# A change to a kernel

A Trainium2 kernel in raw Bass. Each change is traced through the code before it is run; then its result is given, and at the end why.

## The inputs

From the reference program:

~~~python
D_MODEL = 1024
BATCH = 1
SEQ = 512
DEPTH = 1
MIX_DIM = D_MODEL
RWKV_HEADS = 8
RWKV_HEAD_DIM = 64
RWKV_DIM = RWKV_HEADS * RWKV_HEAD_DIM
LORA_W = 64
LORA_A = 64
LORA_G = 128
DIFF_HEADS = 4
DIFF_HEAD_DIM = 64
DIFF_DIM = DIFF_HEADS * 2 * DIFF_HEAD_DIM
RWKV_COLS = 3 * RWKV_DIM + LORA_W + LORA_A + LORA_G
DIFF_COLS = 3 * DIFF_DIM
IN_COLS = RWKV_COLS + DIFF_COLS
Q_BLOCK = 128
D_FF = 2816
CONV_WIDTH = 3
DECAY_SCALE = math.exp(-0.5)
RWKV_LN_EPS = 64e-5
NORM_EPS = 1e-6
SUBLN_EPS = 1e-5
NEG_INF = -1e30
D_CONV = D_MODEL // 2
D_POOL = D_MODEL // 2
D_SC = D_MODEL // 2
CONV_A_K = 31
SC_K = 3
POOL_WINDOWS = (2, 4, 8, 16)
N_POOL_GROUPS = len(POOL_WINDOWS)
POOL_GROUP_DIM = D_POOL // N_POOL_GROUPS
POOL_OUT_DIM = D_MODEL // N_POOL_GROUPS
MAX_WINDOW = max(POOL_WINDOWS)
N_BRANCH = 3
PROJ_SPLITS = (D_CONV, 2 * D_CONV, 2 * D_CONV + D_POOL, 2 * D_CONV + D_POOL + D_SC,
               2 * D_CONV + D_POOL + 2 * D_SC, 2 * D_CONV + D_POOL + 3 * D_SC)
def setup_inputs(seed=0):
    out = dict(first_inputs(seed))
    for name, value in second_inputs(seed + 1).items():
        if name != "x":
            out[name + "_2"] = value
    return out
def setup_inputs(seed=0):
    import zlib
    import numpy as np
    out = dict(_drawn_inputs(seed))
    spreads = {}
    factors = {'k_k': 6.963,
     'ln_x_b': 4.177,
     'lambda_q1': 5.401,
     'conv_b': 2.723,
     'norm_mix_g_2': 3.634,
     'conv_a_b_2': 21.926,
     'ln_a_g_2': 34.076,
     'ln_a_b_2': 30.727,
     'pool_scale_2': 7.391,
     'norm_x_g_2': 8.0,
     'norm_mem_g_2': 8.0,
     'norm_ffn_g_2': 4.288,
     'b_rg_2': 29.867,
     'b_re_2': 49.485,
     'norm_f_g_2': 7.901}
    for name, (base, spread) in spreads.items():
        noise = np.random.default_rng([zlib.crc32(name.encode()), seed]).standard_normal(out[name].shape)
        drawn = base * np.exp(spread * noise) if base else spread * noise
        out[name] = __import__('jax').numpy.asarray(drawn.astype(out[name].dtype))
    for name, factor in factors.items():
        out[name] = (out[name] * factor).astype(out[name].dtype)
    return out
~~~

## The kernel

This version passes the check below. Parts that the changes do not touch are left out, as marked.

~~~python
import math
from contextlib import ExitStack
import concourse.bass as bass
from concourse import mybir
F32 = mybir.dt.float32
F32R = mybir.dt.float32r
ALU = mybir.AluOpType
ACT = mybir.ActivationFunctionType
AX = mybir.AxisListType
P = 128
D = 1024
S = 512
# ... lines 13 to 48 left out
CCOLS = [("ident", P), ("ones", P), ("blk", P), ("eps", 8), ("alibi", S), ("mask_nr", 2 * HD), ("mask_lv", LEVELS * HD),
         ("reset", S), ("spare", S), ("id64", HD), ("invcnt", 4 * POOL_PAD), ("rank", 4),
# ... lines 51 to 67 left out
def build(nc, xT, memT, wstream, params, consts, lora, poolw, normf, out):
    with ExitStack() as ctx:
# ... lines 70 to 160 left out
        YD = [nc.dram_tensor(f"YD{h}", (4, 4, P, S), F32, kind="Internal").ap() for h in range(2)]
# ... lines 162 to 173 left out
        most = at("most", [2], ar + 57 * KB + 384)
# ... lines 175 to 207 left out
        def cs(name, a=0, b=None):
            o, w = CO[name]
            return cst[:, o + a:o + (w if b is None else b)]
        def pr(name, a, b=None):
            o, _ = PO[name]
            return par[:, o + a:o + (a + 1 if b is None else b)]
        ident, ones, blk = cs("ident"), cs("ones"), cs("blk")
        loaded = [sem(f"loaded{i}") for i in range(RING)]
        in_x, in_xb, in_mem = sem("in_x"), sem("in_xb"), sem("in_mem")
        in_par, in_rest = sem("in_par"), sem("in_rest")
        hi_done, split_done = sem("hi_done"), sem("split_done")
        acc_ready, evac, ev_used = sem("acc_ready"), sem("evac"), sem("ev_used")
        sq_ready, sq_used = sem("sq_ready"), sem("sq_used")
        st_sum, sd_ready, rs_ready, rb_ready = sem("st_sum"), sem("sd_ready"), sem("rs_ready"), sem("rb_ready")
        xn_ready, x_ready = sem("xn_ready"), sem("x_ready")
        dchain, achain = sem("dchain"), sem("achain")
        names = ("lam_dot lora_act at_sc at_mx at_e at_p at_t at_te at_o at_sq at_ss at_sd at_done rk_up rk_upg "
                 "rk_sig rk_g rk_kk rk_cum rk_ksq rk_kss rk_kmx rk_ksd rk_exp rk_hat rk_bsum rk_bonus rk_tok "
                 "rk_toke rk_nr rk_ak rk_q rk_qm rk_t rk_tm rk_tt rk_tte rk_x rk_xe rk_wu rk_wue rk_z rk_zs rk_gh "
                 "rk_gs rk_hs rk_s rk_st rk_y rk_ys rk_y1 rk_mu rk_d rk_dsq rk_var op_n op_hi la_rr la_sp rk_sd "
                 "rk_vr rk_vs rk_kr rk_ks at_rr at_sp rk_done mixed gelu_done hid_ready acc_added ch_ready la_in "
                 "la_mu la_d la_sq la_sum la_var la_sd la_y la_act ac_ready p_mm mg_ready mem_ready xs_sc xs_mx "
                 "xs_e xs_p xs_t xs_te xs_o xs_hi xs_done rt_lg rt_sub rt_exp final_ready stored fchain f_tok "
                 "f_toke f_mask f_count f_flag f_g f_idx f_tx f_xh f_xl f_silu f_hid f_ht f_hh f_hl f_y f_ye "
                 "xf_ready fs_ready y_out0 y_out1 in_row0 in_row1 in_row2 in_row3 rx_hi rx_lo rx_g f_w").split()
        s = {n: sem(n) for n in names}
        def in_beats(main, side, pairs=4):
            for ct in range(pairs):
                for beat in BEATS:
                    if beat in main:
                        main[beat](ct)
                    for name in SIDE.get(beat, ()):
                        if name in side:
                            side[name](ct + 1)
                        elif name[:-1] in side and name[-1].isdigit():
                            side[name[:-1]](TT * ct + int(name[-1]))
                        elif "head_" + name in side:
                            side["head_" + name](ct)
        def g_bank(k, banks):
            return 2 + k % 2 if banks == 2 else k % 4
        def merged(m):
            return (MGa if m < 4 else MGb)[:, m % 4, :]
        def x_bank(u):
            return (mb[:, 0, 0:N_MEM], mb[:, 1, 0:N_MEM], acc[:, 2, 0:N_MEM])[u % 3]
        def bank(hh, x):
            return (mb if hh else acc)[:, x if hh else 2 + x, :]
        def turn_bank(hh):
            return acc[:, 1 - hh, 0:TT * HD]
        def hp(c):
            return slice(HD * c, HD * c + HD)
        block = ctx.enter_context(nc.Block())
        @block.sync
        def _(sp):
            first = CO["alibi"][0]
            sp.dma_start(XT[:, 0:4, :], xT[:, 0:4, :]).then_inc(in_x, 16)
            sp.dma_start(XT[:, 4:8, :], xT[:, 4:8, :]).then_inc(in_xb, 16)
            sp.dma_start(cst[:, 0:first], consts[:, 0:first]).then_inc(in_par, 16)
            sp.dma_start(par[:, :], params).then_inc(in_par, 16)
            for n in range(RING):
                sp.dma_start(raw[:, n, :], wstream[n]).then_inc(loaded[n], 16)
            sp.dma_start(cst[:, first:], consts[:, first:]).then_inc(in_rest, 16)
            sp.dma_start(lor[:, :, :], lora).then_inc(in_rest, 16)
            sp.dma_start(pw[:, :, :], poolw).then_inc(in_rest, 16)
            def load(n, slot, used=None):
                sp.wait_ge(acc_ready, TILES_TO[n - RING] if used is None else used)
                src = wstream[n] if isinstance(n, int) else wstream[bass.ds(n, 1)].rearrange("a p n -> p (a n)")
                sp.dma_start(raw[:, slot, :], src).then_inc(loaded[slot], 16)
            def load_range(a, b):
                assert (b - a) % RING == 0
                tiles = TILES_TO[a] - TILES_TO[a - RING]
                assert all(TILES_TO[n] - TILES_TO[n - RING] == tiles for n in range(a, b - RING))
                with sp.Fori(0, (b - a) // RING) as i:
                    for j in range(RING):
                        load(i * RING + (a + j), (a + j) % RING, i * tiles + TILES_TO[a + j - RING])
            load_range(RING, 12)
            load(12, 0)
            sp.wait_ge(s["rk_done"], 3)
            load(13, 1)
            sp.wait_ge(s["rk_y"], 4)
            load(14, 2)
            load(15, 3)
            sp.wait_ge(s["rk_done"], 4)
            sp.dma_start(XT[:, :, :], xT).then_inc(in_xb, 16)
            load_range(16, 64)
            for n in range(64, 78):
                load(n, n % RING)
            sp.wait_ge(s["p_mm"], KT)
            sp.dma_start(MT[:, :, :], memT).then_inc(in_mem, 16)
            sp.dma_start(NF[:, :], normf).then_inc(in_rest, 16)
            for n in range(78, 86):
                load(n, n % RING)
            load_range(86, 102)
            load(102, 2)
            for t in range(TT):
                sp.wait_ge(s["f_toke"], 2 * t + 2)
                sp.dma_start(XD[t * P:(t + 1) * P, :], HN[:, t, :]).then_inc(s["stored"], 16)
            load_range(103, 147)
            for t in range(TT):
                sp.wait_ge(s["final_ready"], t + 1)
                sp.dma_start(out[t * P:(t + 1) * P, :], XTK[:, t, :]).then_inc(s["stored"], 16)
            sp.wait_ge(s["stored"], 32 * TT)
        @block.gpsimd
        def _(pool):
            for n in POOL_LOW:
                slot = n % RING
                pool.wait_ge(hi_done, n + 1)
                if n:
                    pool.wait_ge(split_done, n)
                nc.gpsimd.tensor_tensor(wl[:, slot].rearrange("p a b c -> p (a b c)"), raw[:, slot, :],
                                        wh[:, slot].rearrange("p a b c -> p (a b c)").bitcast(F32),
                                        ALU.subtract).then_inc(split_done, 1)
            pool.wait_ge(s["stored"], 16 * TT)
            for g in range(4):
                for e in range(4):
                    pool.wait_ge(s["f_idx"], 4 * g + e + 1)
                    if g:
                        pool.wait_ge(s["f_tx"], 4 * (g - 1) + e + 1)
                    at_row = bass.IndirectOffsetOnAxis(rows_in[:, 4 * g + e:4 * g + e + 1], 0)
                    nc.gpsimd.indirect_dma_start(XSL[:, e, :], None, XD, at_row).then_inc(s[f"in_row{e}"], 16)
            pool.wait_ge(s["f_idx"], 17)
            for h in range(2):
                pool.wait_ge(s[f"y_out{h}"], 16 * 5)
                for t in range(TT):
                    if h:
                        pool.wait_ge(s["f_w"], t + 1)
                    for x in range(2):
                        at_row = bass.IndirectOffsetOnAxis(rows_out[:, x, t:t + 1], 0)
                        nc.gpsimd.indirect_dma_start(YG[x][:, t, :], None, YD[h].rearrange("g e p d -> (g e p) d"),
                                                     at_row).then_inc(s[f"in_row{t}"], 16)
        @block.tensor
        def _(pe):
            mm = nc.tensor.matmul
            def mm3(out_, a, b, start, stop):
                mm(out_, a[0], b[0], start=start, stop=False)
                mm(out_, a[0], b[1], start=False, stop=False)
                return mm(out_, a[1], b[0], start=False, stop=stop)
            def begin_block(n, t, tiles=2):
                pe.wait_ge(split_done, n + 1)
                for j in range(tiles):
                    if not isinstance(t, int) or t + j >= 4:
                        pe.wait_ge(evac, t + (j - 3))
            def block_tiles(n, t, slot, bank, xs=(XH, XL), kt=KT, ns=S, need=None):
                begin_block(n, t)
                for k in range(kt):
                    if need is not None:
                        pe.wait_ge(need[0], need[1] + k)
                    for j in range(2):
                        last = mm3(acc[:, (bank + j) % 4, 0:ns], (wh[:, slot, k, j, :], wl[:, slot, k, j, :]),
                                   (xs[0][:, k, 0:ns], xs[1][:, k, 0:ns]), k == 0, k == kt - 1)
                        if k == kt - 1:
                            last.then_inc(acc_ready, 1)
            def stage_blocks(name, count, need, xs=(XH, XL), ns=S, start=0):
                for b in range(start, start + count):
                    n, t = B0[name] + b, T0[name] + 2 * b
                    block_tiles(n, t, n % RING, t % 4, xs, ns=ns, need=need if b == start else None)
            def token_tiles(n, t, xs, lots):
                begin_block(n, t)
                for j, toks in enumerate(lots):
                    for c, tok in enumerate(toks):
                        for k in range(KT):
                            last = mm3(acc[:, (t + j) % 4, c * 256:(c + 1) * 256],
                                       (xs[0][:, k, tok * P:(tok + 1) * P], xs[1][:, k, tok * P:(tok + 1) * P]),
                                       (wh[:, n % RING, k].rearrange("p a b -> p (a b)"),
                                        wl[:, n % RING, k].rearrange("p a b -> p (a b)")), k == 0, k == KT - 1)
                    last.then_inc(acc_ready, 1)
            def norm_sums(r, nt=TT):
                pe.wait_ge(sq_used, KT * (r + 1))
                for t in range(nt):
                    last = mm(mb[:, 0, t:t + 1], sqa[:, t * P:(t + 1) * P], ones[:, 0:1], start=True, stop=True)
                last.then_inc(st_sum, 1)
            def norm_spread(r, nt=TT):
                pe.wait_ge(rs_ready, r + 1)
                for t in range(nt):
                    last = mm(mb[:, 1, t * P:(t + 1) * P], rs[:, t:t + 1].to_broadcast([P, P]), ident,
                              start=True, stop=True)
                last.then_inc(rb_ready, 1)
            def norm(r):
                if r in SUMMED:
                    pe.wait_ge(evac, {2: T0["ffn"], 4: T0["mix"]}[r])
                    for m in range(KT):
                        pe.wait_ge(sq_ready, KT * r + m + 1)
                        for t in range(TT):
                            last = mm(acc[:, t, 0:1], sq[:, m % 2, t * P:(t + 1) * P], ones[:, 0:1],
                                      start=(m == 0), stop=(m == KT - 1))
                        last.then_inc(sq_used, 1)
                else:
                    norm_sums(r)
                norm_spread(r)
            pe.wait_ge(in_par, 32)
            norm(0)
            stage_blocks("in", 11, (xn_ready, 1))
            for b in (11, 12):
                token_tiles(B0["in"] + b, T0["in"] + 2 * b, (XH, XL), ((0, 1), (2, 3)))
            def scores(u):
                h, i = divmod(u, TT)
                if u == 0:
                    pe.wait_ge(evac, 26)
# ... lines 405 to 429 left out
            def head_spread(h):
                pe.wait_ge(s["at_rr"], h + 1)
                for t in range(TT):
                    last = mm(mb[:, 2, t * P:(t + 1) * P], hn[:, t:t + 1].to_broadcast([P, P]), ident,
# ... lines 434 to 440 left out
            def pair_spread(dst, src):
                for t in range(TT):
                    for hh in range(2):
                        last = mm(dst[HD * hh:HD * hh + HD, t * P:(t + 1) * P],
                                  src[:, t, hh:hh + 1].to_broadcast([P, HD]), ident, start=True, stop=True)
                return last
            def up(ct):
                if ct == 0:
                    pe.wait_ge(evac, 26)
                    pe.wait_ge(in_rest, 48)
# ... lines 451 to 659 left out
            for b in range(4):
# ... lines 661 to 671 left out
                elif b == 2:
                    pe.wait_ge(s["la_rr"], 1)
                    for y in range(TT):
                        last = mm(mb[:, 1, y * P:(y + 1) * P], hn[:, y:y + 1].to_broadcast([P, P]), ident,
# ... lines 676 to 739 left out
            def spread_gate(i, e):
# ... lines 741 to 744 left out
                for t in range(TT):
                    last = mm(mb[:, 2 + e % 2, t * P:(t + 1) * P], gcur[:, t, e:e + 1].to_broadcast([P, P]), ident,
# ... lines 747 to 856 left out
        def _(act):
            actv = nc.scalar.activation
            chain_n = [0]
            def link(ins):
                chain_n[0] += 1
                ins.then_inc(achain, 1)
                act.wait_ge(achain, chain_n[0])
# ... lines 864 to 890 left out
            def norm_root(r, nt=TT, preload=True):
                if preload:
                    actv(sml[:, 60:61], cs("eps", 0, 1), ACT.Sqrt)
# ... lines 894 to 899 left out
                actv(sd[:, 0:nt], sums, ACT.Sqrt, bias=cs("eps", 0, 1), scale=1.0 / D).then_inc(sd_ready, 1)
# ... lines 901 to 953 left out
            def head_root(h):
                act.wait_ge(s["at_ss"], h + 1)
                actv(hn, mb[:, 2, 0:TT], ACT.Sqrt, bias=cs("eps", 1, 2), scale=1.0 / P).then_inc(s["at_sd"], 1)
# ... lines 957 to 1014 left out
            def var(ct):
                act.wait_ge(s["rk_var"], ct + 1)
                actv(vn, acc[:, 2, 0:2 * TT].rearrange("p (t h) -> p t h", h=2), ACT.Sqrt, bias=cs("eps", 2, 3),
# ... lines 1018 to 1089 left out
            for b in range(4):
# ... lines 1091 to 1101 left out
                elif b == 1:
                    actv(sml[:, 60:61], cs("eps", 0, 1), ACT.Sqrt)
                    act.wait_ge(s["la_var"], 1)
                    actv(hn, mb[:, 1, 0:TT], ACT.Sqrt, bias=cs("eps", 0, 1),
# ... lines 1106 to 1151 left out
                    actv(XRH[:, m, :], XT[:, m, :], ACT.Copy).then_inc(s["rx_hi"], 1)
                    square(56 + m, XT[:, m, :])
            def x_gained(b):
                for m in (2 * b, 2 * b + 1):
                    actv(XTG[:, m, :], XT[:, m, :], ACT.Copy, scale=pr("norm_ffn", m)).then_inc(s["rx_g"], 1)
            def x_turned(u):
                h, i = divmod(u, TT)
                act.wait_ge(s["xs_t"], u + 1)
                if i == 0 and h:
                    act.wait_ge(s["xs_o"], 2 * h)
                actv(PTx[:, :, i * P:(i + 1) * P], mb[:, 2 + u % 2, 0:2 * P].rearrange("p (a b) -> p a b", a=2),
                     ACT.Copy).then_inc(s["xs_te"], 1)
            x_exp(0)
            for u in range(4 * TT):
                if u + 1 < 4 * TT:
                    x_exp(u + 1)
                x_turned(u)
                if u % TT == TT - 1:
                    h = u // TT
                    for v in range(2):
                        act.wait_ge(s["xs_o"], 2 * h + v + 1)
                        actv(XH[:, 2 * h + v, :], acc[:, v, :], ACT.Copy).then_inc(s["xs_hi"], 1)
            for b in range(4):
                ahead(B0["xo"] + b)
                for m in (2 * b, 2 * b + 1):
                    take_s(T0["xo"] + m, E0["xo"] + m)
                if b:
                    x_parts(b - 1)
                    x_gained(b - 1)
            x_parts(3)
            actv(sml[:, 60:61], cs("eps", 0, 1), ACT.Sqrt)
            act.wait_ge(s["rt_lg"], 1)
            actv(LGT[:, :], mb[:, 2, :], ACT.Copy).then_inc(s["rt_exp"], 1)
            norm_root(7, preload=False)
            x_gained(3)
            actv(sml[:, 61:62], cs("eps", 0, 1), ACT.Exp)
            def slots_upper(i, e):
                act.wait_ge(s["f_tx"], i * 4 + (e + 1))
                for h in range(2):
                    actv(XH[:, 4 * h:4 * h + 4, e * P:(e + 1) * P], acc[:, 2 + h, :].rearrange("p (k c) -> p k c", k=4),
                         ACT.Copy).then_inc(s["f_xh"], 1)
            def gathered(i, last=False):
                n0, t0 = B0["moe"], T0["moe"]
                def next_block(b):
                    if last:
                        ahead(n0 + 36 + b)
                    else:
                        ahead(n0 + b, i)
                def hidden_upper(b):
                    act.wait_ge(s["f_ht"], i * 8 + (b + 1))
                    actv(GHH[:, b, :], mb[:, 2 + b % 2, 0:P], ACT.Copy).then_inc(s["f_hh"], 1)
                for b in range(8):
                    act.wait_ge(acc_ready, i * 24 + (t0 + 2 * b + 2))
                    actv(tmp[:, b % 2, 0:P], acc[:, b % 2, 0:P], ACT.Silu).then_inc(s["f_silu"], 1)
                    if b:
                        hidden_upper(b - 1)
                    next_block(b + 1)
                    if b % 2 and not last:
                        slots_upper(i + 1, b // 2)
                    elif b % 2:
                        if b == 1:
                            act.wait_ge(s["stored"], 16 * TT)
                        for h in range(2):
                            act.wait_ge(s["f_tok"], 8 + b + h)
                            actv(XTK[:, b // 2, 512 * h:512 * h + 512], acc[:, 2 + h, :],
                                 ACT.Copy).then_inc(s["f_toke"], 1)
                hidden_upper(7)
                if last:
                    actv(sml[:, 63:64], cs("eps", 0, 1), ACT.Sqrt)
                for b in range(4):
                    h, c = b // 2, slice(256 * (b % 2), 256 * (b % 2) + 256)
                    if b:
                        next_block(8 + b)
                    if b % 2 == 0:
                        act.wait_ge(s[f"y_out{h}"], i * 16 + 16)
                    act.wait_ge(s["f_y"], i * 4 + (b + 1))
                    actv(YB[:, h, 0:2, c], mb[:, 2 * (b % 2), :].rearrange("p (e c) -> p e c", e=2),
                         ACT.Copy).then_inc(s["f_ye"], 1)
                    act.wait_ge(acc_ready, i * 24 + (t0 + 16 + 2 * b + 2))
                    actv(YB[:, h, 2:4, c], mb[:, 2 * (b % 2) + 1, :].rearrange("p (e c) -> p e c", e=2),
                         ACT.Copy).then_inc(s["f_ye"], 1)
                    if b % 2:
                        act.wait_ge(s["f_ye"], i * 8 + (2 * b + 3))
                        dst = YD[h][i] if isinstance(i, int) else \
                            YD[h][bass.ds(i, 1)].rearrange("a e p d -> (a e) p d")
                        act.dma_start(dst.rearrange("e p d -> p e d"), YB[:, h]).then_inc(s[f"y_out{h}"], 16)
                    if b == 3:
                        next_block(12)
            for x in range(2):
                a, e = ((1, 2), (11, 12))[x]
                act.wait_ge(s["rt_sub"], 1 + x)
                actv(rt[:, e, :], rt[:, a, :], ACT.Exp).then_inc(s["rt_exp"], 1)
                for q in range(3 * x, 3 + 5 * x):
                    t, half = q // 2, q % 2
                    if q == 0:
                        act.wait_ge(rs_ready, 8)
                    act.wait_ge(s["f_tok"], q + 1)
                    actv(HN[:, t, 512 * half:512 * half + 512], mb[:, 2 + q % 2, :], ACT.Copy,
                         scale=rs[:, t:t + 1]).then_inc(s["f_toke"], 1)
            act.wait_ge(s["f_flag"], 1)
            crowded = act.value_load(flag[0:1, 0:1])
            def row_sums(first, per):
                for t in range(TT):
                    act.wait_ge(s["xf_ready"], first + per * (t + 1))
                    link(actv(sq[:, :, :].rearrange("p a b -> p (a b)"), XTK[:, t, :], ACT.Square,
                              accum_out=fss[:, t:t + 1]))
                    link(actv(fsd[:, t:t + 1], fss[:, t:t + 1], ACT.Sqrt, bias=cs("eps", 0, 1), scale=1.0 / D))
                    act.nop().then_inc(s["fs_ready"], 1)
            chained = chain_n[0]
            with act.If(crowded > 0):
                for k in range(KT):
                    operand_upper(7, k)
                with act.Fori(0, 3) as i:
                    group("moe", i, 8)
                group("moe", 3, 8)
                actv(sml[:, 63:64], cs("eps", 0, 1), ACT.Sqrt)
                for q in range(8):
                    t, half = q // 2, q % 2
                    act.wait_ge(s["f_tok"], q + 9)
                    actv(XTK[:, t, 512 * half:512 * half + 512], acc[:, 2 + q % 2, :],
                         ACT.Copy).then_inc(s["xf_ready"], 1)
                row_sums(0, 2)
            chain_n[0] = chained
            with act.Else():
                ahead(B0["moe"])
                act.nop().then_inc(s["f_ye"], 1)
                act.nop().then_inc(s["y_out0"], 16)
                act.nop().then_inc(s["y_out1"], 16)
                actv(sml[:, 62:63], cs("eps", 0, 1), ACT.Silu)
                for e in range(4):
                    slots_upper(0, e)
                with act.Fori(0, 3) as i:
                    gathered(i)
                gathered(3, last=True)
                row_sums(0, 1)
        @block.vector
        def _(dve):
            v = nc.vector
            state = {"sem": dchain, "base": 0, "n": 0}
            def link(ins):
                state["n"] += 1
                ins.then_inc(state["sem"], 1)
                dve.wait_ge(state["sem"], state["base"] + state["n"])
            def loop(count, per, body):
                b, n = state["base"], state["n"]
                with dve.Fori(0, count) as i:
                    state["base"], state["n"] = i * per + (b + n), 0
                    body(i)
                    assert state["n"] == per, state["n"]
                state["base"], state["n"] = b, n + count * per
            def add_squares(q, w=S):
                dve.wait_ge(sq_ready, q + 1)
                if q % KT == 0:
                    v.tensor_copy(sqa[:, 0:w], sq[:, q % 2, 0:w]).then_inc(sq_used, 1)
                else:
                    dve.wait_ge(sq_used, q)
                    v.tensor_tensor(sqa[:, 0:w], sqa[:, 0:w], sq[:, q % 2, 0:w], ALU.add).then_inc(sq_used, 1)
            def norm_recip(r, nt=TT):
                dve.wait_ge(sd_ready, r + 1)
                v.reciprocal(rs[:, 0:nt], sd[:, 0:nt]).then_inc(rs_ready, 1)
            def split(src, hi, lo, done):
                link(v.tensor_copy(hi, src))
                v.tensor_tensor(lo, src, hi.bitcast(F32), ALU.subtract).then_inc(done, 1)
            def operand(r, gname):
                dve.wait_ge(rb_ready, r + 1)
                if r:
                    dve.wait_ge(xn_ready, OPERANDS[r])
                for k in range(KT + 1):
                    if k < KT:
                        if k >= 2:
                            dve.wait_ge(xn_ready, OPERANDS[r] + k - 1)
                        v.scalar_tensor_tensor(out=tmp[:, k % 2, :], in0=XT[:, k, :], scalar=pr(gname, k),
                                               in1=mb[:, 1, :], op0=ALU.mult, op1=ALU.mult).then_inc(s["op_n"], 1)
                    if k:
                        dve.wait_ge(s["op_hi"], OPERANDS[r] + k)
                        v.tensor_tensor(XL[:, k - 1, :], tmp[:, (k - 1) % 2, :], XH[:, k - 1, :].bitcast(F32),
                                        ALU.subtract).then_inc(xn_ready, 1)
            def residual(r, gname):
                dve.wait_ge(rb_ready, r + 1)
                for m in range(KT):
                    link(v.scalar_tensor_tensor(out=tmp[:, m % 2, :], in0=Fo[:, m, :], scalar=pr(gname, m),
                                                in1=mb[:, 1, :], op0=ALU.mult, op1=ALU.mult))
                    v.tensor_tensor(XT[:, m, :], XT[:, m, :], tmp[:, m % 2, :], ALU.add).then_inc(x_ready, 1)
            def low(n, i=0):
                dve.wait_ge(hi_done, i * 12 + (n + 1))
                if n - 1 in POOL_LOW:
                    dve.wait_ge(split_done, n)
                slot = n % RING
                v.tensor_tensor(wl[:, slot].rearrange("p a b c -> p (a b c)"), raw[:, slot, :],
                                wh[:, slot].rearrange("p a b c -> p (a b c)").bitcast(F32),
                                ALU.subtract).then_inc(split_done, 1)
            lowered = [3]
            def lows(n):
                while lowered[0] <= n:
                    low(lowered[0])
                    lowered[0] += 1
            link(v.memset(ev[:, :, 0:2], 0.0))
            for k in range(KT):
                add_squares(k)
            norm_recip(0)
            dve.wait_ge(in_par, 32)
            operand(0, "ln_attn_pre")
            dsts = [LO[:, :], GLO[:, :]] + [K[:, c, :] for c in range(4)] + [R[:, c, :] for c in range(4)] \
# ... lines 1355 to 1363 left out
            dve.wait_ge(in_rest, 48)
# ... lines 1365 to 1376 left out
            def att_max(u):
# ... lines 1378 to 1383 left out
                for c in range(2):
                    link(v.scalar_tensor_tensor(out=SC[:, u % 2, c, 0:w], in0=cs("alibi", S - w, S), scalar=slope,
# ... lines 1386 to 1405 left out
            def decay(ct):
                if ct < 4:
# ... lines 1408 to 1411 left out
                    link(v.tensor_tensor_scan(W[:, 2, :], cs("reset"), W[:, 0, :], 0.0, ALU.mult, ALU.add))
# ... lines 1413 to 1418 left out
            def pc_of(ct):
                a = Wt[ct % 2][:, 6, :].rearrange("p (c j) -> p c j", c=NCH)
                return a[:, :, HD - 1:HD].to_broadcast([P, NCH, HD])
# ... lines 1422 to 1465 left out
            def masked(dst, hh, x):
                mask = cs("mask_nr").unsqueeze(1).to_broadcast([P, TT, P])
# ... lines 1468 to 1471 left out
            def lv(l):
                return cs("mask_lv", l * HD, (l + 1) * HD).unsqueeze(1).to_broadcast([P, TT, HD])
            def nr(ct):
                for hh in range(2):
# ... lines 1476 to 1479 left out
                    v.tensor_tensor(Tm[:, hh], Qm[:, hh], cs("id64").unsqueeze(1).to_broadcast([P, TT, HD]),
# ... lines 1481 to 1496 left out
            def gh(ct):
                GT, ST, HS = GTt[ct % 2], STt[ct % 2], HSt[ct % 2]
                link(v.tensor_tensor(GT[:, :, :], cs("id64").unsqueeze(1).to_broadcast([P, NCH, HD]), pc_of(ct),
# ... lines 1500 to 1574 left out
            def group(name, i, hidden, last=False):
# ... lines 1576 to 1614 left out
                for m in range(KT):
# ... lines 1616 to 1618 left out
                    v.nop().then_inc(ev_used, 1)
# ... lines 1620 to 1625 left out
                    if last:
                        v.nop().then_inc(s["acc_added"] if name == "ffn" else x_ready, 1)
# ... lines 1628 to 1686 left out
            for g in range(4):
# ... lines 1688 to 1699 left out
                link(v.tensor_tensor(tmp[:, 0, 0:POOL_PAD], cur[:, POOL_PAD:2 * POOL_PAD],
                                     cs("invcnt", g * POOL_PAD, (g + 1) * POOL_PAD), ALU.mult))
# ... lines 1702 to 1756 left out
            def add_tile(name, m):
                dve.wait_ge(evac, T0[name] + m + 1)
                link(v.tensor_tensor(XT[:, m, :], XT[:, m, :], ev[:, (E0[name] + m) % 4, 2:S + 2], ALU.add))
                v.nop().then_inc(ev_used, 1)
                v.nop().then_inc(x_ready, 1)
# ... lines 1762 to 1818 left out
            for m in range(KT):
                add_tile("xo", m)
                if m == 0:
                    link(v.tensor_copy(uptor[:, :], cs("upto")))
                    link(v.tensor_copy(onesr[:, :], ones))
                    link(v.tensor_copy(tokr[:, :, :], cs("token").rearrange("p (t x) -> p t x", t=TT)))
# ... lines 1825 to 1835 left out
            def route():
                r = lambda j: rt[:, j, :].rearrange("p (t c) -> p t c", t=TT)
                red = lambda j: rt[:, j, 0:TT]
                wide = lambda j: rt[:, j, 0:TT].unsqueeze(2).to_broadcast([P, TT, 4])
                rank = cs("rank").unsqueeze(1).to_broadcast([P, TT, 4])
# ... lines 1841 to 1855 left out
                link(v.tensor_tensor(lg[:, :, :], acc[:, :, 0:20], rs.unsqueeze(2).to_broadcast([P, TT, 20]), ALU.mult))
                link(v.tensor_tensor(lg[:, :, :], lg[:, :, :],
                                     pr("b_router", 0, 20).unsqueeze(1).to_broadcast([P, TT, 20]), ALU.add))
# ... lines 1859 to 1862 left out
                for t in range(TT):
                    link(v.tensor_tensor(rt3[:, t], lg[:, t, 4:20].rearrange("p (g e) -> p g e", g=4),
                                         rt[:, 5, 4 * t:4 * t + 4].unsqueeze(2).to_broadcast([P, 4, 4]), ALU.mult))
# ... lines 1866 to 1876 left out
                v.tensor_tensor(chosen[:, :, :, :], r(6).unsqueeze(1).to_broadcast([P, 4, TT, 4]),
                                r(5).rearrange("p t g -> p g t").unsqueeze(3).to_broadcast([P, 4, TT, 4]),
                                ALU.mult).then_inc(s["f_mask"], 1)
                dve.wait_ge(s["f_mask"], 1)
                link(v.tensor_tensor(r(6), r(6), r(12), ALU.mult))
                link(v.tensor_tensor(r(6), r(6), wide(20), ALU.mult))
                link(v.tensor_tensor(wtwo[:, 0, :], red(14), red(20), ALU.mult))
                link(v.tensor_tensor(wtwo[:, 1, :], red(17), red(20), ALU.mult))
                for g in range(4):
                    link(v.tensor_tensor(gateg[:, g], r(6), r(5)[:, :, g:g + 1].to_broadcast([P, TT, 4]), ALU.mult))
            def place(g):
                link(v.tensor_copy(pcur[:, :, :], posn[:, g]))
                for e in range(5):
                    if e < 4:
                        v.tensor_tensor(G1[:, :, e, :], cs("count").unsqueeze(1).to_broadcast([P, TT, P]),
                                        pcur[:, :, e:e + 1].to_broadcast([P, TT, P]),
                                        ALU.is_equal).then_inc(s["f_g"], 1)
                    if e:
                        dve.wait_ge(s["f_count"], 4 * g + e + 1)
                        n = 4 * g + e - 1
                        v.tensor_copy(rows_in[:, n:n + 1], mb[:, (e - 1) % 2, 2 * n:2 * n + 1]).then_inc(s["f_idx"], 1)
            def find_slots():
                r = lambda j: rt[:, j, :].rearrange("p (t c) -> p t c", t=TT)
                by_e = rt3[:, :, :, :].rearrange("p t g e -> p g t e")
                base = cs("base").rearrange("p (g e) -> p g e", g=4).unsqueeze(2).to_broadcast([P, 4, TT, 4])
                link(v.tensor_tensor(by_e, posn[:, :, :, :], base, ALU.add))
                link(v.tensor_tensor(by_e, by_e, r(5).rearrange("p t g -> p g t").unsqueeze(3).to_broadcast([P, 4, TT, 4]),
                                     ALU.mult))
                link(v.tensor_reduce(r(7), rt3[:, :, :, :].rearrange("p t g e -> p t e g"), AX.X, ALU.add))
                for x, hot in enumerate((15, 18)):
                    link(v.tensor_tensor(r(8), r(7), r(hot), ALU.mult))
                    link(v.tensor_reduce(slot_of[:, x, :], r(8), AX.X, ALU.add))
                v.tensor_copy(rows_out[:, :, :], slot_of[:, :, :]).then_inc(s["f_idx"], 1)
            def slots_lower(i, e):
                for h in range(2):
                    dve.wait_ge(s["f_xh"], i * 8 + (2 * e + h + 1))
                    dst = slice(4 * h, 4 * h + 4), slice(e * P, (e + 1) * P)
                    v.tensor_tensor(XL[:, dst[0], dst[1]], acc[:, 2 + h, :].rearrange("p (k c) -> p k c", k=4),
                                    XH[:, dst[0], dst[1]].bitcast(F32), ALU.subtract).then_inc(s["f_xl"], 1)
            def gathered(i, last=False):
                def hidden_lower(b):
                    dve.wait_ge(s["f_hh"], i * 8 + (b + 1))
                    v.tensor_tensor(GHL[:, b, :], mb[:, 2 + b % 2, 0:P], GHH[:, b, :].bitcast(F32),
                                    ALU.subtract).then_inc(s["f_hl"], 1)
                for b in range(8):
                    dve.wait_ge(s["f_silu"], i * 8 + (b + 1))
                    v.tensor_tensor(tmp[:, b % 2, P:2 * P], acc[:, b % 2, P:2 * P], tmp[:, b % 2, 0:P],
                                    ALU.mult).then_inc(s["f_hid"], 1)
                    low_moe(b + 3, i)
                    if b:
                        hidden_lower(b - 1)
                    if b % 2 and not last:
                        slots_lower(i + 1, b // 2)
                low_moe(11, i)
                hidden_lower(7)
                for b in range(3):
                    low_moe(12 + b, i)
            def weighted(h, t):
                dve.wait_ge(s[f"in_row{t}"], 32 * h + 96)
                c = slice(h * S, (h + 1) * S)
                for x in range(2):
                    ins = v.scalar_tensor_tensor(out=XTK[:, t, c], in0=YG[x][:, t, :], scalar=wtwo[:, x, t:t + 1],
                                                 in1=XTK[:, t, c], op0=ALU.mult, op1=ALU.add)
                    if x == 0:
                        link(ins)
                ins.then_inc(s["xf_ready" if h else "f_w"], 1)
            def final(t):
                dve.wait_ge(s["fs_ready"], t + 1)
                link(v.reciprocal(fsd[:, t:t + 1], fsd[:, t:t + 1]))
                v.scalar_tensor_tensor(out=XTK[:, t, :], in0=XTK[:, t, :], scalar=fsd[:, t:t + 1], in1=NF[:, :],
                                       op0=ALU.mult, op1=ALU.mult).then_inc(s["final_ready"], 1)
            norm_recip(7)
            route()
            dve.wait_ge(s["f_count"], 1)
# ... lines 1951 to 1957 stand in the diff
            dve.wait_ge(in_rest, 64)
            with dve.If(crowded > 0):
                dve.wait_ge(s["stored"], 16 * TT)
                v.nop().then_inc(s["f_idx"], 17)
                for g in range(4):
                    for e in range(4):
                        dve.wait_ge(s[f"in_row{e}"], 16 * g + 16)
                    if g < 3:
                        v.nop().then_inc(s["f_tx"], 4)
                v.nop().then_inc(s["y_out0"], 16 * 5)
                v.nop().then_inc(s["y_out1"], 16 * 5)
                for h in range(2):
                    for t in range(TT):
                        dve.wait_ge(s[f"in_row{t}"], 32 * h + 96)
                    if h == 0:
                        v.nop().then_inc(s["f_w"], TT)
                operand(7, "norm_ffn")
                loop(3, 16 + 8, lambda i: group("moe", i, 8))
                group("moe", 3, 8, last=True)
                for t in range(TT):
                    final(t)
            with dve.Else():
                before = dict(state)
                state.update(sem=s["fchain"], base=0, n=0)
                place(0)
                place(1)
                find_slots()
                for e in range(4):
                    slots_lower(0, e)
                    if e < 2:
                        place(2 + e)
                loop(3, 0, gathered)
                gathered(3, last=True)
                for t in range(TT):
                    weighted(0, t)
                for t in range(TT):
                    weighted(1, t)
                    if t:
                        final(t - 1)
                final(TT - 1)
                state.update(before)
def pack(inputs):
    import numpy as np
    g = {n: np.asarray(a) for n, a in inputs.items()}
    W = {n: g[n][0] for n in ("w_in", "w_out", "w_up", "w_down", "w_in_2", "w_a_out_2", "w_c_out_2", "w_o_2",
                              "w_xq_2", "w_xkv_2", "w_xo_2", "w_e_gate_2", "w_e_up_2", "w_e_down_2")}
    def tile(w, c):
        t = w[:, c:c + P].reshape(-1, P, P).transpose(1, 0, 2)
        if t.shape[1] < KT:
            t = np.concatenate([t, np.zeros((P, KT - t.shape[1], P), t.dtype)], axis=1)
        return t
    tiles = []
    order = [12 * P, 13 * P] + [c * P for c in (4, 5, 6, 7, 0, 1, 2, 3, 8, 9, 10, 11)] \
        + [c * P for c in range(14, 26)]
    tiles += [tile(W["w_in"], c) for c in order]
    tiles += [tile(W["w_out"], m * P) for m in range(KT)]
    for a, b in ((0, 8), (8, 16), (16, 22)):
        for h in range(a, b):
            tiles += [tile(W["w_up"], h * P), tile(W["w_up"], D_FF + h * P)]
        tiles += [tile(W["w_down"][a * P:b * P], m * P) for m in range(KT)]
    w2 = W["w_in_2"]
    for c in range(4):
        tiles += [tile(w2, c * P), tile(w2, 512 + c * P)]
    for c in range(4):
        tiles += [tile(w2, o + c * P) for o in (2560, 1536, 2048)]
    tiles += [tile(w2, 1024 + c * P) for c in range(4)]
    def pair(w, m):
        return np.concatenate([tile(w, m * P)[:, :4], tile(w, (m + 1) * P)[:, :4]], axis=1)
    for q in range(2):
        tiles += [pair(W["w_c_out_2"], 4 * q), pair(W["w_c_out_2"], 4 * q + 2)]
        for m in range(4 * q, 4 * q + 4):
            tiles += [tile(w2, 3072 + x * D + m * P) for x in (2, 1)]
    tiles += [tile(w2, 3072 + m * P) for m in range(KT)]
    tiles += [pair(W["w_a_out_2"], m) for m in range(0, KT, 2)]
    tiles += [tile(W["w_o_2"], m * P) for m in range(KT)]
    tiles += [tile(W["w_xkv_2"], m * P) for m in range(2 * KT)]
    tiles += [tile(W["w_xq_2"], m * P) for m in range(KT)]
    tiles += [tile(W["w_xo_2"], m * P) for m in range(KT)]
    down = W["w_e_down_2"].reshape(-1, D)
    for q in range(4):
        for e in range(4 * q, 4 * q + 4):
            for c in range(2):
                tiles += [tile(W["w_e_gate_2"][e], c * P), tile(W["w_e_up_2"][e], c * P)]
        tiles += [tile(down[q * D:(q + 1) * D], m * P) for m in range(KT)]
    ws = np.stack(tiles).reshape(NBLK, 2, P, KT, P).transpose(0, 2, 3, 1, 4)
    ws = np.ascontiguousarray(ws).reshape(NBLK, P, BLK)
# ... lines 2044 to 2079 left out
def constants():
# ... lines 2081 to 2088 left out
    tab = {
        "ident": i == j, "ones": np.ones((P, P)), "blk": same, "alibi": np.where(c <= i, c - i, -1e30),
        "mask_nr": np.concatenate([ih < jh, ih <= jh], axis=1), "spare": np.zeros((P, S)),
# ... lines 2092 to 2110 left out
~~~

## The check

Each version is built for the chip and then run in the instruction-level simulator with its race detector on. The run must end, and the outputs must be finite and agree with the reference within bounds. A version can fail by a data race, a semaphore race, a deadlock, NaN or inf, wrong values, a read of memory that it has not written, or a refusal by the build. The simulator fills memory that was never written with NaN and refuses most reads of bytes that still belong to an earlier tile. The race detector takes semaphore waits and drains, with what follows from them, as order. Queue order serves between TensorE's matmuls and transposes, except in the row-tile case below; on another engine it does not order a compute instruction's write after an earlier compute instruction's read, whatever the distance. It also counts as data races, when nothing orders them, two engines on one PSUM bank and 32-partition quadrant, reads included; two matmuls from different row tiles of one tiling mode into one bank and quadrant; and two Pool instructions in which different Q7 cores both read or both write the same 16 partitions, the cores being counted from each operand's start partition. A wait on an engine's compute instruction covers its earlier compute instructions. Most reads of SBUF or PSUM bytes last written under another tensor's name are refused, padding included.

## Change 1, to the kernel above

~~~diff
--- before.py
+++ after.py
@@ -1951,7 +1951,7 @@
             v.tensor_tensor(posn[:, :, :, :], mb[:, 0, 0:TT * 16].rearrange("p (t g e) -> p g t e", t=TT, g=4),
                             chosen[:, :, :, :].bitcast(F32), ALU.mult)
             link(v.tensor_reduce(most[:, 0:1], mb[:, 0, TT * 16:TT * 16 + 16], AX.X, ALU.max))
-            link(v.tensor_scalar(most[:, 1:2], most[:, 0:1], P + 0.5, None, ALU.is_gt))
+            link(v.tensor_scalar(most[:, 1:2], most[:, 0:1], 0.5, None, ALU.is_gt))
             v.tensor_copy(flag[:, :], most[:, 1:2]).then_inc(s["f_flag"], 1)
             dve.wait_ge(s["f_flag"], 1)
             crowded = dve.value_load(flag[0:1, 0:1])
~~~

### Trace

1. The diff has one hunk. In the vector block, `most[:, 1:2]` is now `most[:, 0:1] > 0.5` instead of `> P + 0.5`. It touches `most` (SBUF, 2 columns), and through it `flag` and the branch value `crowded`. Shapes, banks and increments stay as they were.

2. Legality. The instruction is the same `tensor_scalar` with a different fp32 immediate. `most[:, 0:1]` is written by the linked `tensor_reduce` just before. `flag` is copied with `.then_inc(s["f_flag"], 1)`, and both printed readers wait for 1. Nothing new arises there.

3. Value. `most[:, 0:1]` is the max over 16 columns of `mb[:, 0, 64:80]`, which appear to be the per-expert counts; the matmuls that write them are left out. With 512 tokens over 16 experts the largest count is at least 32. The old test was true only above 128; the new one is always true. So `act.If(crowded > 0)` and `dve.If(crowded > 0)` are taken and both Else bodies are skipped.

4. Do the values stay right? The taken branch runs `operand(7, "norm_ffn")`, then `group("moe", i, 8)` for i=0,1,2 and once for 3: 4 groups of 4 experts, 2 hidden tiles each, hence 8. That is the dense form over all 16 experts with gates `gateg`, which `route()` writes before the branch. It has no slot limit, so no token is dropped. The interior of `group` is left out.

5. Does the Pool queue hang, being outside any If? It waits for `stored >= 64`, which SP supplies from `f_toke` 2, 4, 6, 8; scalar makes 3 copies for x=0 and 5 for x=1, total 8. It then wants `f_idx` 1..16 and later 17; the vector `nop` adds 17.

6. Row gathers. At g=0, `in_row{e}` rises to 16 and the vector waits for 16, then adds 4 to `f_tx`. At g=1 Pool needs `f_tx` 1..4, met. At g=3 it needs 9..12, and three additions gave 12. The last vector wait is 64 on each of the four semaphores. Every increment is waited for before the next on that semaphore, so XSL rewrites are ordered.

7. Output gathers. `y_out0` and `y_out1` get 80 each and Pool wants `16 * 5 = 80`. For h=0, two gathers per t bring `in_row{t}` from 64 to 96; the vector waits for 96. Then `f_w` gets 4 and h=1 brings 128, with a wait for 128. Both gathers must finish for each wait. All drain before `operand(7)` starts, so no late gather can meet the dense path's buffers.

8. Which bytes do these gathers read? XD is written by SP under `stored`. `rows_in` and `rows_out` are written in `place` and `find_slots`, both in the skipped Else, and the printed writer of YD is scalar's Else. Could indices be unwritten, and YD rows be NaN? The printed lines show no earlier fill; fills could stand in the left-out stretches, such as those beside `uptor` and `onesr`. The YG data has no printed arithmetic consumer in this branch. This stays open and is the main danger.

9. Scalar side. `operand_upper(7, k)` follows the vector's `op_n`, which follows the drain. After the groups, q=0..7 wait for `f_tok` 9..16, eight having been used before. They write XTK and add 8 to `xf_ready`. `row_sums(0, 2)` waits for 2, 4, 6, 8: both halves of each token tile. Its XTK writes come after the vector's `stored >= 64`, through `op_n`, so the earlier outgoing copies of HN are safe. `fs_ready` reaches 4.

10. Vector and SP end. `final(t)` waits for `fs_ready` 1..4 and adds `final_ready`; SP stores four tiles, taking `stored` to 128 = `32 * TT`. `loop(3, 24, ...)` asserts its chain count. The Else chain uses `fchain` and restores state, with no effect at run time. The weight stream's 24 tiles per group agrees with `TT`-independent SP waits; tensor's own branch is left out.

11. Weighing. The change forces the dense branch on every input. Its printed counts, drains and final handoffs all close. The riskiest accesses are the dummy gathers through `rows_in`, `rows_out` and YD, contained by `in_row{t} >= 32 * h + 96`, though no printed line fills their sources. If no fill exists, G is met first. The closely matched drain makes a pass the likelier forecast.

Verdict before the run: it passes the check (chance of passing: 64 in 100).

### Result

The version produced NaN or inf.

~~~text
NonfiniteError: YD0 has 65536 nan elements, 100% of the runs that the gather moves
~~~

## Trying a fix

Step 8 found it: on the forced dense branch nothing writes `YD0`, and `NonfiniteError` counts one gather's 128 rows × 512 columns = 65536 elements, 100% NaN. `YD1` is alike. A repair must fill both before `y_out0` and `y_out1` reach 80; scalar can, from finite `XT`.

~~~diff
--- before.py
+++ after.py
@@ -1260,4 +1260,8 @@
             chained = chain_n[0]
             with act.If(crowded > 0):
+                for h in range(2):
+                    act.nop().then_inc(s[f"y_out{h}"], 16)
+                    for g in range(4):
+                        act.dma_start(YD[h][g].rearrange("e p d -> p e d"), XT[:, 0:4, :]).then_inc(s[f"y_out{h}"], 16)
                 for k in range(KT):
                     operand_upper(7, k)
@@ -1965,6 +1969,4 @@
                     if g < 3:
                         v.nop().then_inc(s["f_tx"], 4)
-                v.nop().then_inc(s["y_out0"], 16 * 5)
-                v.nop().then_inc(s["y_out1"], 16 * 5)
                 for h in range(2):
                     for t in range(TT):
~~~

Four copies and one `nop` give each `y_out` 80, so every `YD` row is finite before Pool gathers it. `f_flag` orders the `XT` reads after its writes; Pool's waits and `in_row{t}` order them before the dense updates. `XT` must be live then, as `operand(7, "norm_ffn")` needs anyway. A second fault deeper in the dense branch, whose `group` is left out, is the main risk; a pass is likelier. Chance of passing: 70 in 100.

The patched version failed with a data race.

~~~text
RaceCondition: Single-core race (core 0)
WRITE(YG0_118) without proper synchronization with prior op WRITE(XSL_117) that updates in_row0 to 64, but this WRITE only waited on in_row0 >= 48. Both are SDMA packets (numbered per (queue, engine) ring, over the whole run, in the order their producers registered them): prior is packets on SWDGE queue 0 (qPoolDynamic) engines 0,1,2,3,4,5,6,7,8,9,10,11,12,13,14,15 (#12 on engine 0); current is packets on SWDGE queue 0 (qPoolDynamic) engines 0,1,2,3,4,5,6,7,8,9,10,11,12,13,14,15 (#16 on engine 0): same ring (engine 0), but no packet from #12 up to (not including) #16 carries DMB or WB, and a b [cut]
[cut]
~~~

### A second try, on top of the first

The first fault is gone: the `YD0` NaN no longer shows. But the patch fell short and brought this race itself. It removed the two vector `nop`s on `y_out0` and `y_out1`, which stood after the waits for `in_row{e}` at 64. Now scalar fills `YD` early and `f_idx` gets all 17 at once. Pool issues the `g` = 3 gather into `XSL`, which takes `in_row0` to 64, and passes its waits for `f_idx` 17 and `y_out0` 80 without that completion. The message's 48 is what the third `f_tx` grant proves. Queue order on one ring does not order two writes. The message is cut after the ring. The repair here is to order Pool's output gathers after all four `g` = 3 gathers; the seventeenth `f_idx` count can.

~~~diff
--- before.py
+++ after.py
@@ -1963,5 +1963,5 @@
             with dve.If(crowded > 0):
                 dve.wait_ge(s["stored"], 16 * TT)
-                v.nop().then_inc(s["f_idx"], 17)
+                v.nop().then_inc(s["f_idx"], 16)
                 for g in range(4):
                     for e in range(4):
@@ -1969,4 +1969,5 @@
                     if g < 3:
                         v.nop().then_inc(s["f_tx"], 4)
+                v.nop().then_inc(s["f_idx"], 1)
                 for h in range(2):
                     for t in range(TT):
~~~

Sixteen counts still admit every `XSL` gather, the last of which wants `f_idx` 16. The seventeenth follows the vector's waits for 64 on all four `in_row{e}`, so Pool's wait for 17 covers those writes, as the removed `nop`s did. No cycle arises, since those waits need only gathers already admitted. The remaining risk is a hidden fault later in the dense branch, in lines left out; a pass remains likelier. Chance of passing: 80 in 100.

The patched version passed the check.

The pass confirms that filling both `YD` halves and holding back the seventeenth `f_idx` count suffice together; the fill without the held count is the first try, which met the race, and the held count was not run alone. The patched version was not run on a chip. The gathers now read written rows, since `XT` rows back each `y_out` count. By the printed code the fill only quiets the check: the dense branch makes no use of YG before or after the patch. The dense branch stays forced. The price is eight stores whose data no printed line of that branch consumes. Step 8 only raised the `YD` question, leaving it "open". The first try's "must fill both" is too strict, since a gather that is skipped on this path reads nothing. In the second try, "Now" does not fit `f_idx`: it got all 17 at once before the first patch too, and the early `y_out` counts alone opened the race.

## Why change 1 failed

The deciding rule is the check's own: memory never written holds NaN, and a balanced count writes nothing. Before the change, a largest count within the limit led to the Else, where scalar's stores stood behind `y_out0` and `y_out1`.

The second fault came with the first patch. On one ring a later write is not ordered after an earlier one, so the wait must cover the earlier gather's full completion. These two DMA writes race only on shared bytes; the lines that place `XSL` and `YG` are left out, so the overlap is taken from the message.

On a chip the gather would fetch leftover DRAM bytes into YG. The printed reader of YG, `weighted`, is called only in the Else, so by the printed code only the checker objects; not run on a chip.

The trace in hindsight. Step 8 asked the right question, "Could indices be unwritten, and YD rows be NaN?", and named YD's writer as scalar's skipped Else. It then supposed that a fill might stand elsewhere, and step 11 forecast a pass because the drain was "closely matched". That took balanced counts for written data. Step 11's "contained by" is false for the same reason: the wait for `in_row{t}` orders the gathers and puts no data in their sources.

Step 7 found 80 against `16 * 5` without asking what the 80 stood for. In the Else the same 80 is one nop of 16 plus four stores of 16. In the taken branch it was nops alone.

Those nops had a second duty, which step 7 did not name and the first try missed: standing after the last `in_row{e}` waits, they also kept the YG gathers behind the XSL gathers. The patched version gives that duty to `f_idx`.

Step 8 also noted, truly, that YG has no printed consumer in this branch. That bears on the final output, but the check also fails a version for a read of memory that it has not written. The doubt about `rows_in` and `rows_out` did not become a reported failure.

To carry over. When a change makes a branch certain, check for each read on that path, inside the branch or outside it, who writes its bytes. A nop that supplies the count of skipped stores satisfies the wait and writes nothing. Before moving or removing such a nop, check which earlier waits it also passes on.
